# A change to a kernel

A Trainium2 kernel in Tile. Each change is traced through the code before it is run; then its result is given, and at the end why.

## The inputs

From the reference program:

~~~python
D_MODEL = 1024
BATCH = 1
SEQ = 512
DEPTH = 1
ROPE_THETA = 500000.0
POS_OFFSET_MAX = 4096
MLA_HEADS = 8
MLA_NOPE = 64
MLA_ROPE = 32
MLA_V = 64
Q_LORA = 256
KV_LORA = 128
ATTN_QBLOCK = 128
MOBA_HEADS = 8
MOBA_HD = 64
MOBA_ROT = MOBA_HD // 4
MOBA_BLOCK = 256
MOBA_TOPK = 3
MOBA_QCHUNK = 128
MIX_WIDTH = MLA_HEADS * MLA_V + MOBA_HEADS * MOBA_HD
IN_COLS = Q_LORA + KV_LORA + MLA_ROPE + 3 * MOBA_HEADS * MOBA_HD
N_EXPERTS = 32
MOE_TOPK = 4
D_FF = 1024
SWIGLU_LIMIT = 7.0
SWIGLU_ALPHA = 1.702
MOE_BLOCK = 128
DN_ALPHA = (2.0 * DEPTH) ** 0.25
DN_BETA = (8.0 * DEPTH) ** -0.25
kernel_name = 'hymba_mla_moba_gptoss_deepnorm'
~~~

The reference program's inputs, by name, type and shape:

~~~text
x: float32 [1, 512, 1024]
positions: int32 [1, 512]
w_in: float32 [1, 1024, 1952]
q_a_norm: float32 [1, 256]
w_q_b: float32 [1, 256, 768]
kv_a_norm: float32 [1, 128]
w_kv_b: float32 [1, 128, 1024]
w_o: float32 [1, 1024, 1024]
ln1_g: float32 [1, 1024]
ln1_b: float32 [1, 1024]
w_router: float32 [1, 1024, 32]
b_router: float32 [1, 32]
w_gate: float32 [1, 32, 1024, 1024]
b_gate: float32 [1, 32, 1024]
w_up: float32 [1, 32, 1024, 1024]
b_up: float32 [1, 32, 1024]
w_down: float32 [1, 32, 1024, 1024]
b_down: float32 [1, 32, 1024]
ln2_g: float32 [1, 1024]
ln2_b: float32 [1, 1024]
~~~

## The kernel

This version passes the check below. Parts that the changes do not touch are left out, as marked.

~~~python
import math
from contextlib import ExitStack
import numpy as np
import concourse.bass as bass
import concourse.tile as tile
from concourse import mybir
from concourse._compat import with_exitstack
F32 = mybir.dt.float32
F32R = mybir.dt.float32r
BF16 = mybir.dt.bfloat16
I32 = mybir.dt.int32
AF = mybir.ActivationFunctionType
ALU = mybir.AluOpType
AX = mybir.AxisListType
PSUM = bass.MemoryType.PSUM
DRAM = bass.MemoryType.DRAM
P = 128
T = 512
NT = T // P
D = 1024
KD = D // P
E = 32
FF = 1024
DN_ALPHA = 2.0 ** 0.25
# ... lines 25 to 27 left out
NBMAX = 64
# ... lines 29 to 38 left out
        off = sum(c.shape[1] for c in cols)
# ... lines 40 to 43 left out
    put("iota", np.tile(np.arange(T)[None, :], (P, 1)))
# ... lines 45 to 77 left out
def kernel_body(ctx: ExitStack, tc: tile.TileContext, a: dict, out: bass.AP, dbg=None):
    nc = tc.nc
    dbg = dbg or {}
    V, S, G, PE = nc.vector, nc.scalar, nc.gpsimd, nc.tensor
    cp = ctx.enter_context(tc.tile_pool(name="cp", bufs=1))
    ring = ctx.enter_context(tc.tile_pool(name="ring", bufs=8))
    dr = ctx.enter_context(tc.tile_pool(name="dr", bufs=1, space=DRAM))
    def rtile(name, dt=F32):
        return ring.tile([P, 4096], dt, tag="ring", name=name)
    NW = CONST.shape[1]
    x1d = dr.tile([T, D], F32, name="x1d")
# ... lines 89 to 92 left out
    xh, xl, xT, wQ, wK, wV, attnT, qmT, kmT = (k8(t_) for t_ in (hxh, hxl, hq, hat, hwk, hwv, hat, hq, hk))
# ... lines 94 to 97 left out
    wo = [t_.rearrange("p (k c) -> p k c", k=4) for t_ in (hwk, hwv)]
# ... lines 99 to 101 left out
    def C(name):
        o, n = _C[name]
        return cst[:, o:o + n]
# ... lines 105 to 107 left out
    identb, cmaskb, ustrb, onesb = (cstb[:, i, :] for i in range(4))
    epst = cp.tile([P, 3], F32, name="epst")
    dumm = epst[:, 2:3]
    tokc = cp.tile([P, NT - 1, 3], BF16, name="tokc")
# ... lines 112 to 126 left out
    ident = C("ident")
# ... lines 128 to 130 left out
    def bank(name):
        return pp.tile([P, 512], F32, tag="b", name=name)
    pE = tc.alloc_tile_pool(name="pE", bufs=1, side="right")
    qkT = pE.tile([P, 8, T], F32, name="qkT")
    vmo = pE.tile([P, NT, 512], F32, name="vmo")
    pB = tc.alloc_tile_pool(name="pB", bufs=1)
# ... lines 137 to 142 left out
    def proj_k(ps, k, h, l, n, ts_=range(NT)):
# ... lines 144 to 154 left out
        for dst, sh, off in ((sn, 0.0, 0.0), (cn, 0.25, math.pi / 2)):
# ... lines 156 to 170 left out
    sins = []
# ... lines 172 to 182 left out
    pjA = [bank(f"pjA{t}") for t in range(NT)]
    tq = trig()
# ... lines 185 to 192 left out
    class Proj:
# ... lines 194 to 198 left out
        def adv(self, n=1):
            for _ in range(n):
                next(self.steps, None)
        def split(self, g):
            if g >= 3 * KD or g in self.spl:
                return
            if g == 2 * KD:
                assert prep_done[0]
                nc.sync.dma_start(wV, a["wB"][2])
            w = (wQ, wK, wV)[g // KD]
            self.spl[g] = wsplit(w[:, g % KD, :], 512, f"s{g}")
# ... lines 210 to 232 left out
        def evac(self, ci, t, ps):
# ... lines 234 to 249 left out
            def tr():
                pt = bank(f"ptok{ci}_{t}")
# ... lines 252 to 255 left out
            self.pend.append(tr)
    pj = Proj()
    lat = pB.tile([P, NT, 416], F32, name="lat")
    latT = pB.tile([P, 3, T], F32, name="latT")
    junk = pB.tile([P, 256], BF16, name="junk")
    ss = pB.tile([P, 2, NT], F32, name="ss")
# ... lines 262 to 281 stand in the diff
    cA, sA = cs[:, 0, :, 0:16], cs[:, 1, :, 0:16]
# ... lines 283 to 289 stand in the diff
    G.tensor_tensor(krt[:, 3], kx1, sA, ALU.mult)
    G.tensor_tensor(kro[:, :, 0, 0:16], krt[:, 0], krt[:, 1], ALU.subtract)
    G.tensor_tensor(kro[:, :, 0, 16:32], krt[:, 2], krt[:, 3], ALU.add)
    G.tensor_copy(kro[:, :, 1:4, :], kro[:, :, 0:1, :].to_broadcast([P, NT, 3, 32]))
    for t in range(NT):
        pt = bank(f"plat{t}")
# ... lines 296 to 300 left out
    pt = bank("pkr")
# ... lines 302 to 307 left out
    for h in range(8):
        if h % 2 == 0:
            ps = bank(f"pkn{h}")
# ... lines 311 to 313 left out
        ps = bank(f"pqm{h}")
# ... lines 315 to 326 left out
        ps = bank(f"pvm{t}")
# ... lines 328 to 332 left out
    class Unit:
# ... lines 334 to 340 left out
        def scores(self):
            pr, i, n, pool, tg = self.pr, self.i, self.n, self.pool, self.tg
            mla = pr < 4
            qs = slice(i * P, (i + 1) * P)
            self.sc = sc = [bank(f"sc{tg}_{s}") for s in range(2)]
            for s in range(2):
                lo = 64 * s
                if mla:
                    PE.matmul(sc[s][:, :n], qmT[0:96, 2 * pr + s, qs], kmT[0:96, 2 * pr + s, :n],
                              start=True, stop=False)
                else:
                    PE.matmul(sc[s][:, :n], qkT[lo:lo + 64, pr - 4, qs], qkT[lo:lo + 64, pr, :n],
                              start=True, stop=False)
            for s in range(2):
                PE.matmul(sc[s][:, i * P:n], identb, cmaskb, start=False, stop=True)
            nmrs = pool.tile([P, 4], F32, tag="nm", name="nm" + tg, bufs=3)
            self.nm, self.rs = nmrs[:, 0:2], nmrs[:, 2:4]
            self.pb = pb0 if self.un % 2 else pool.tile([P, 2, T], F32, tag="pb", name="pb" + tg)
            for s in range(2):
                V.tensor_reduce(self.nm[:, s:s + 1], sc[s][:, :n], AX.X, ALU.max, negate=True)
            for s in range(2):
                S.activation(self.pb[:, s, :n], sc[s][:, :n], AF.Exp, bias=self.nm[:, s:s + 1], scale=1.0,
                             accum_out=self.rs[:, s:s + 1])
        def norm(self):
            n = self.n
            V.reciprocal(self.rs, self.rs)
            for s in range(2):
                V.tensor_scalar(self.pb[:, s, :n], self.pb[:, s, :n], self.rs[:, s:s + 1], None, ALU.mult)
        def trans(self):
            n, i = self.n, self.i
            self.PT = PTb[self.un % 2]
            for s in range(2):
                pt = bank(f"pt{self.tg}_{s}")
                for j in range(i + 1):
                    PE.transpose(pt[:, j * P:(j + 1) * P], self.pb[:, s, j * P:(j + 1) * P], ident)
                if s == 0:
                    V.tensor_copy(self.PT[:, s, 0:n], pt[:, 0:n])
                else:
                    S.copy(self.PT[:, s, 0:n], pt[:, 0:n])
        def av(self):
            pr, i = self.pr, self.i
            pv = bank("av" + self.tg)
            v, hh = (vml, pr) if pr < 4 else (vmo, pr - 4)
            for j in range(i + 1):
                for s in range(2):
                    c0 = (2 * hh + s) * 64
# ... lines 387 to 450 stand in the diff
    pB.release()
    accp = ctx.enter_context(tc.tile_pool(name="accp", bufs=1))
    acc = accp.tile([P, NT, D], F32, name="acc")
    RT = accp.tile([P, NT, 5, E], BF16, name="RT")
    PG = accp.tile([P, NT, 2 * E], F32, name="PG")
    TTr = accp.tile([P, T], F32R, name="TT")
    TT = TTr.bitcast(F32)
    psel = accp.tile([96, E], BF16, name="psel")
    ordi = accp.tile([1, E], I32, name="ordi")
    nbi = accp.tile([1, 1], I32, name="nbi")
    cnt = accp.tile([P, E + 1], F32, name="cnt")
    rank = accp.tile([P, 1], F32, name="rank")
    capc = accp.tile([P, 1], F32, name="capc")
    nbc = accp.tile([P, 1], F32, name="nbc")
# ... lines 465 to 470 stand in the diff
    lng = p2.tile([P, 2, D], F32, name="lng")
    wr = p2.tile([P, KD, E], F32, name="wr")
    bst = [acc[0:96, 2 + i, :] for i in range(2)]
# ... lines 474 to 479 stand in the diff
    nc.sync.dma_start(lng[:, 0, :], a["ln1_g"].partition_broadcast(P))
    nc.sync.dma_start(lng[:, 1, :], a["ln1_b"].partition_broadcast(P))
    nc.sync.dma_start(wr, a["w_router"])
    nc.sync.dma_start(br, a["b_router"].partition_broadcast(P))
    lnb = p2.tile([P, KD], F32, name="lnb")
    nc.sync.dma_start(lnb, a["ln1_bT"])
    load_acc(1)
    def wload(src, e, name, nchunk=1):
        sv = src[e].rearrange("o (p k) f -> p (o k f)", p=P)
        ts = []
        for h in range(2):
            w = rtile(f"{name}{h}")
            n = 4096 // nchunk
            for c in range(nchunk):
                nc.sync.dma_start(w[:, n * c:n * c + n], sv[:, 4096 * h + n * c:4096 * h + n * c + n])
            ts.append(w.rearrange("p (k f) -> p k f", k=4))
        return ts
    e0 = bass.ds(0, 1)
    early = [wload(a["w_gate"], e0, "wg0"), wload(a["w_up"], e0, "wu0")]
# ... lines 499 to 502 left out
    def bias_prep(i):
# ... lines 504 to 506 left out
        G.tensor_tensor(bs[64:96], bs[64:96], b3[64:96, i], ALU.subtract)
        yield
        S.copy(b3[32:64, i], bs[32:64])
        S.copy(b3[64:96, i], bs[64:96])
        G.tensor_tensor(bs[64:96], bs[64:96], b3[64:96, i], ALU.subtract)
        yield
# ... lines 513 to 524 stand in the diff
            PE.matmul(pb_[:, 0:E], lnb[:, k:k + 1].to_broadcast([P, P]), wr[:, k, :], start=(k == 0),
                      stop=(k == KD - 1))
        V.tensor_tensor(br, br, pb_[:, 0:E], ALU.add)
        V.tensor_scalar(sel32, iota[:, 0:E], C("eid"), None, ALU.is_equal)
    def gen_ln(t):
        z = acc[:, t, :]
        st = p2.tile([P, 2, 6], F32, tag="lnst", name=f"lnst{t}", bufs=2)
        mv = p2.tile([P, 2], F32, tag="lnmv", name=f"lnmv{t}", bufs=2)
        nb = p2.tile([P, 1], F32, tag="lnnb", name=f"lnnb{t}", bufs=2)
        for h in range(2):
            V.bn_stats(st[:, h, :], z[:, h * 512:(h + 1) * 512])
            if t == NT - 1:
                yield
        V.bn_aggr(mv, st)
        S.activation(nb, mv[:, 1:2], AF.Sqrt, scale=1.0, bias=epst[:, 1:2])
        yield
        for h in range(2):
            hs = slice(512 * h, 512 * h + 512)
# ... lines 543 to 554 stand in the diff
            V.scalar_tensor_tensor(x1[:, hs], z[:, hs], nb, lng[:, 1, hs], ALU.mult, ALU.add)
        nc.sync.dma_start(x1d[t * P:(t + 1) * P, :], x1)
        if "x1" in dbg:
            nc.sync.dma_start(dbg["x1"][t * P:(t + 1) * P, :], x1)
        yield
# ... lines 560 to 574 stand in the diff
        mi = p2.tile([P, 8], mybir.dt.uint32, tag="mi8", name=f"mi8{t}")
        tv = p2.tile([P, 4], F32, tag="tv", name=f"tv{t}")
        ts, nv0 = tsn[:, t, 0:1], tsn[:, t, 1:2]
        mif = p2.tile([P, 4], F32, tag="mif", name=f"mif{t}")
        eq = p2.tile([P, 4, E], F32, tag="eq", name=f"eq{t}")
        V.max(mx, lg)
# ... lines 581 to 592 stand in the diff
        V.tensor_tensor(eq, iota[:, 0:E].unsqueeze(1).to_broadcast([P, 4, E]),
                        mif.unsqueeze(2).to_broadcast([P, 4, E]), ALU.is_equal)
        V.tensor_reduce(maskd[:, t, 0, :], eq.rearrange("p k e -> p e k"), AX.X, ALU.max)
        V.tensor_scalar(nv0, mx[:, 0:1], -1.0, None, ALU.mult)
# ... lines 597 to 701 stand in the diff
    ip = p3.tile([P, 2], F32, name="ip")
    iz = p3.tile([P, 4], F32, name="iz")
    Yo = [z_.rearrange("p a b -> p (a b)").rearrange("p (a b) -> p a b", a=2) for z_ in Z]
    ipo = iz[:, 0:2]
    def bdown_load():
        b = p3.tile([P, D], F32, tag="xg", name="bds")[0:96]
# ... lines 708 to 710 left out
    def bdown_prep(b):
        S.copy(bd3, b)
        V.tensor_tensor(bd3[32:64], b[32:64], bd3[32:64].bitcast(F32), ALU.subtract)
# ... lines 714 to 730 left out
    def gather(n, ii, ix, large):
# ... lines 732 to 735 left out
        xg = p3.tile([P, D], F32, tag="xg", name=f"xg{n}")
        G.indirect_dma_start(out=xg[0:Cn], out_offset=None, in_=x1d,
                             in_offset=bass.IndirectOffsetOnAxis(ap=ii[0:Cn], axis=0))
        return xg
    def route_info(n, oh, rhs_t, large):
# ... lines 741 to 746 left out
        V.tensor_reduce(gt[:, 0:nx], xs[:, 0:nx, 2:5], AX.X, ALU.add)
        return ii, ix, gt
    def route(n, oh, rhs_t, large):
        ii, ix, gt = route_info(n, oh, rhs_t, large)
# ... lines 751 to 757 stand in the diff
            for j in range(4):
# ... lines 759 to 783 stand in the diff
                q = (c - lam) % 4
                PE.matmul(ps[32 * c:32 * c + 32, 0:256], ht[:, k, :], wd[k // 4][:, k % 4, q * 256:(q + 1) * 256],
                          start=(k == 0), stop=(k == KD - 1))
    def swi_g1(n, pgt, N):
        g = p3.tile([P, N], F32, tag=f"g{N}", name=f"g{n}")
        sg = p3.tile([P, 512], F32, tag="sg", name=f"sg{n}")[:, 0:N]
        V.tensor_scalar(g, pgt, 7.0, None, ALU.min)
        S.activation(sg, g, AF.Sigmoid, scale=1.702)
        return g, sg
    def swi_g2(g, sg):
        V.tensor_tensor(g, g, sg, ALU.mult)
    def swi_u(n, g, pup, N):
        u = p3.tile([P, 512], F32, tag="sg", name=f"u{n}") if N == 512 else \
            p3.tile([P, N], F32, tag=f"u{N}", name=f"u{n}")
# ... lines 798 to 800 left out
    class Combine:
        def __init__(self, pair, grp, t, first):
            self.pair, self.grp, self.t, self.first = pair, grp, t, first
        def prep(self):
            ts_ = slice(self.t * P, (self.t + 1) * P)
# ... lines 806 to 833 left out
        ts_ = slice(t * P, (t + 1) * P)
# ... lines 835 to 854 left out
        pt = ps_tr(f"pht{n}")
# ... lines 856 to 859 left out
    nop2 = lambda: None
    def step_small(n, par, xt, sel, wg, wu, wd, ix, gt, cbs, pre=nop2, mid=nop2):
# ... lines 862 to 866 left out
        g, sg = swi_g1(n, pg_, 512)
# ... lines 868 to 877 left out
        pu_ = ps_gu(f"pu{n}")
# ... lines 879 to 886 left out
            cbs[3].mm()
            cbs[3].add()
# ... lines 889 to 901 stand in the diff
        swi_g2(g, sg)
        mid()
        gz, sgz = swi_g1(f"z{n}", pgz[:, 0:256], 256)
        pu_ = ps_gu(f"pu{n}")
        puz = ps_gu(f"puz{n}")
# ... lines 907 to 912 stand in the diff
        hT = transpose_h(n, h)
        mat32(puz[:, 0:256], xt, wu, sel, b3[:, 1, :], range(KD - 1, KD))
        mid2()
        h32 = swi_u(f"z{n}", gz, puz[:, 0:256], 256)
        pd = ps_gu(f"pd{n}")
        mat64(pd, hT, wd, None, None, par, range(0, 4))
        hT3 = p3.tile([P, KD, 32], F32, tag="hT3", name=f"hT3{n}")
        pt = ps_tr(f"pht3{n}")
# ... lines 921 to 952 left out
        t2 = ob[:, 1152:1152 + NBMAX]
# ... lines 954 to 957 left out
        on = ob[0:32, 1700:1700 + P]
# ... lines 959 to 973 left out
        ps = ps_tr("ovs").rearrange("p a b -> p (a b)")
# ... lines 975 to 977 left out
        V.tensor_scalar(t2, ind, C("eid"), None, ALU.mult)
# ... lines 979 to 1029 left out
        wg = wload(a["w_gate"], es, f"wg{s}")
        us, ds = ([rtile(f"{n}{s}{h}") for h in range(2)] for n in ("wu", "wd"))
# ... lines 1032 to 1052 left out
    lam_of, nl = {}, 0
    for s in range(E):
        if LARGE[s]:
# ... lines 1056 to 1062 stand in the diff
        scr_off[0] += n
        return scr[0:rows, o:o + n]
    pbk = sct(2 * E)
    pcol = sct(E, E)
    def prep_counts():
        pc = bank("pc")
        for t in range(NT):
            PE.matmul(pc[:, 0:E], onesb, maskd[:, t, 0, :], start=(t == 0), stop=(t == NT - 1))
        for t in range(NT):
            PE.matmul(pc[:, E:E + 1], maskd[:, t].rearrange("p a e -> p (a e)"), onesb[:, 0:1],
                      start=(t == 0), stop=(t == NT - 1))
        ptt = bank("ptt")
        for t in range(NT):
            PE.transpose(ptt[:, t * P:(t + 1) * P], pg[:, t].rearrange("p a e -> p (a e)"), ident)
        V.tensor_copy(cnt, pc[:, 0:E + 1])
        krow = sct(E)
        kcol = sct(1)
        V.scalar_tensor_tensor(krow, cnt[:, 0:E], 32.0, C("keyrow"), ALU.mult, ALU.add)
        V.scalar_tensor_tensor(kcol, cnt[:, E:E + 1], 32.0, C("keycol"), ALU.mult, ALU.add)
        S.copy(TTr, ptt)
        gtj = sct(E)
        V.tensor_scalar(gtj, krow, kcol, None, ALU.is_gt)
        V.tensor_reduce(rank, gtj, AX.X, ALU.add)
        V.tensor_scalar(psel, C("seqrow")[0:96], rank[0:96], None, ALU.is_equal)
# ... lines 1087 to 1093 stand in the diff
        V.tensor_copy(ordi, po[0:1, 0:E])
        ppg = bank("ppg").rearrange("p (t c) -> p t c", t=NT)[:, :, 0:2 * E]
        for t in range(NT):
# ... lines 1097 to 1115 stand in the diff
        V.tensor_copy(nbb, nbc[0:E])
        V.tensor_scalar(memb, pl_, 0.0, None, ALU.is_ge)
        V.tensor_scalar(nonm, pl_, 0.0, None, ALU.is_lt)
    def late_pe():
        pn = bank("pn")
        PE.matmul(pn[0:1, 0:1], nbb, onesb[0:E, 0:1], start=True, stop=True)
        V.tensor_copy(nbi, pn[0:1, 0:1])
        pe = bank("plr")
        for t in range(NT):
            PE.matmul(pe[:, t:t + 1], ustrb, memb[:, t:t + 1], start=True, stop=(t == 0))
            for t2 in range(t):
# ... lines 1127 to 1133 stand in the diff
        V.tensor_tensor(off, tk_[:, 0:NT], tk_[:, NT:2 * NT], ALU.add)
        V.tensor_scalar(off, off, ex[:, NT:NT + 1], None, ALU.add)
        V.scalar_tensor_tensor(off, ex[:, 0:NT], -2.0, off, ALU.mult, ALU.add)
        V.tensor_tensor(off, off, nonm, ALU.mult)
        V.tensor_tensor(pl_, ex[:, 0:NT], off, ALU.add)
    outv = out.rearrange("t (h d) -> (t h) d", h=2)
    lnv = {}
    def ln2_stats(t):
        st = p3.tile([P, 2, 6], F32, tag="lnst", name=f"lnst2{t}", bufs=2)
        mv = p3.tile([P, 2], F32, tag="lnmv", name=f"lnmv2{t}", bufs=4)
        nb = p3.tile([P, 2], F32, tag="lnnb", name=f"lnnb2{t}", bufs=4)
# ... lines 1145 to 1149 left out
    def ln2_apply(t, mode, later=None):
        mv, nb = lnv[t]
# ... lines 1152 to 1154 left out
        for h in range(2):
            hs = slice(512 * h, 512 * h + 512)
# ... lines 1157 to 1185 left out
        g, sg = swi_g1(n, pg_, 512)
# ... lines 1187 to 1218 left out
        pu_ = ps_gu(f"pu{n}")
# ... lines 1220 to 1243 left out
        S.activation(sd, dl, AF.Sqrt, scale=1.0, bias=epst[:, 1:2])
# ... lines 1245 to 1248 left out
        G.indirect_dma_start(out=outv, out_offset=bass.IndirectOffsetOnAxis(ap=idx, axis=0), in_=res, in_offset=None)
# ... lines 1250 to 1252 left out
    def redo(nv):
# ... lines 1254 to 1257 left out
        for t in range(NT):
# ... lines 1259 to 1262 left out
            for c in range(2):
                av = acc[:, t, c * 512:(c + 1) * 512]
                V.scalar_tensor_tensor(av, av, oh[:, T + t:T + t + 1], cb[c], ALU.mult, ALU.add)
        overflow(nv)
        S.activation(dumm, epst[:, 0:1], AF.Sqrt)
        for t in range(NT):
            ln2_stats(t)
            ln2_apply(t, "AA")
# ... lines 1271 to 1277 stand in the diff
    ohs = {}
    for s in range(E):
        if s == 0:
            weights[1] = (next1[0], wload(a["w_up"], e1, "wu1"), wload(a["w_down"], e1, "wd1"))
        elif s + 2 < E:
# ... lines 1283 to 1286 left out
        wg, wu, wd = weights.pop(s)
        xg, ix, gt = routed.pop(s, (None, None, None))
        def ld(s=s):
# ... lines 1290 to 1293 left out
        def oh_(s=s):
            if s + 2 < E:
                ohs[s + 2] = roh(s + 2)
                if s + 2 == E - 1:
                    G.tensor_copy(ohf, ohs[s + 2][:, :, 0:64])
        lam = lam_of.get(s)
        args = (xts.pop(s), psel[:, s:s + 1], wg, wu, wd, ix, gt)
        if s == 0:
            def mid0():
# ... lines 1303 to 1312 stand in the diff
            if s == E - 2:
                ixp = ix
            step_small(s, s % 2, *args, queue, oh_, ld)
# ... lines 1316 to 1378 left out
~~~

## The check

Each version is built for the chip and then run in the instruction-level simulator with its race detector on. The run must end, and the outputs must be finite and agree with the reference within bounds. A version can fail by a data race, a semaphore race, a deadlock, NaN or inf, wrong values, a read of memory that it has not written, or a refusal by the build. The simulator fills memory that was never written with NaN and refuses most reads of bytes that still belong to an earlier tile. Tile gives a tile its slot at its first write; tiles of one tag take their slots in the order in which the code first writes them, while other ready work may be reordered; a deadlock over slots is found when the kernel is built.

## Change 1, to the kernel above

~~~diff
--- before.py
+++ after.py
@@ -262,20 +262,28 @@
     kro = pB.tile([P, NT, 4, 32], F32, name="kro")
     krt = pB.tile([P, 4, NT, 16], F32, name="krt")
     SC_A = 1.0 / math.sqrt(96.0)
+    def squares(*ts_):
+        for t in ts_:
+            S.activation(junk[:, 0:256], pjA[t][:, 0:256], AF.Square, accum_out=ss[:, 0, t:t + 1])
+            S.activation(junk[:, 0:128], pjA[t][:, 256:384], AF.Square, accum_out=ss[:, 1, t:t + 1])
     pj.split(0)
     pj.split(1)
+    next(tq, None)
+    pj.split(2)
     for _ in tq:
         pass
-    for dst in sins:
+    for dst in sins[:3]:
         S.activation(dst, dst, AF.Sin)
-    for t in range(NT):
-        S.activation(junk[:, 0:256], pjA[t][:, 0:256], AF.Square, accum_out=ss[:, 0, t:t + 1])
-        S.activation(junk[:, 0:128], pjA[t][:, 256:384], AF.Square, accum_out=ss[:, 1, t:t + 1])
+    pj.adv(4)
+    squares(0, 1)
+    S.activation(sins[3], sins[3], AF.Sin)
+    pj.adv(2)
+    squares(2, 3)
     S.activation(ss[:, 0, :], ss[:, 0, :], AF.Sqrt, scale=1.0 / 256, bias=epst[:, 0:1])
     S.activation(ss[:, 1, :], ss[:, 1, :], AF.Sqrt, scale=1.0 / 128, bias=epst[:, 0:1])
     for t in range(NT):
         S.copy(lat[:, t, 384:416], pjA[t][:, 384:416])
-    pj.adv(2)
+    pj.adv(1)
     V.reciprocal(ss, ss)
     V.tensor_scalar(ss[:, 0, :], ss[:, 0, :], SC_A, None, ALU.mult)
     kx1, kx2 = lat[:, :, 384:400], lat[:, :, 400:416]
@@ -283,7 +291,7 @@
     for t in range(NT):
         V.tensor_scalar(lat[:, t, 0:256], pjA[t][:, 0:256], ss[:, 0, t:t + 1], None, ALU.mult)
         V.tensor_scalar(lat[:, t, 256:384], pjA[t][:, 256:384], ss[:, 1, t:t + 1], None, ALU.mult)
-    pj.adv(3)
+    pj.adv(1)
     G.tensor_tensor(krt[:, 0], kx1, cA, ALU.mult)
     G.tensor_tensor(krt[:, 1], kx2, sA, ALU.mult)
     G.tensor_tensor(krt[:, 2], kx2, cA, ALU.mult)
@@ -387,64 +395,39 @@
                     PE.matmul(pv[64 * s:64 * s + 64, 0:P], v[:, j, c0:c0 + 64],
                               self.PT[:, s, j * P:(j + 1) * P], start=(j == 0), stop=(j == i))
             S.copy(attnT[:, pr, i * P:(i + 1) * P], pv[:, 0:P])
-            if pr >= 4:
-                moba_av[i] += 1
     pipe = [None, None]
-    def run_units(units, fill, flush=False):
-        for u in units + ([None, None] if flush else []):
+    def run_units(units, fill):
+        for u in units:
             p1, p2_ = pipe
-            if u is not None:
-                u.scores()
+            u.scores()
             if p1 is not None:
                 p1.trans()
             fill(u, 0)
             if p2_ is not None:
                 p2_.av()
-            if u is not None:
-                u.norm()
+            u.norm()
             fill(u, 1)
             pipe[:] = [u, p1]
     seqB = [(pr, i) for i in range(NT) for pr in range(4)] + [(pr, 0) for pr in range(4, 8)]
-    mix_pos = [0]
     mixps = {}
-    moba_av = [0] * NT
-    mix_seq = [(0, k) for k in range(KD)] + [(1, k) for k in range(4)] + [(NT - 1, k) for k in range(4)]
-    mix_seq += [(1, k) for k in range(4, KD)] + [(2, k) for k in range(KD)] + [(NT - 1, 4)]
-    def mix_step():
-        if mix_pos[0] == len(mix_seq):
-            return False
-        t, k = mix_seq[mix_pos[0]]
-        if k >= 4 and moba_av[t] < 4:
-            return False
-        mix_pos[0] += 1
-        last = t == NT - 1
-        if k == 0 or (last and k == 4):
-            mixps[t] = [bank(f"mx{t}{k}{h}") for h in range(2)]
+    def mix(t, k):
+        if k == 0:
+            mixps[t] = [bank(f"mx{t}{h}") for h in range(2)]
         ps = mixps[t]
-        ts_ = slice(t * P, (t + 1) * P)
         for h in range(2):
             hs = slice(512 * h, 512 * h + 512)
-            for kk in range(4, KD) if last and k >= 4 else (k,):
-                PE.matmul(ps[h], attnT[:, kk, ts_], wo[kk // 4][:, kk % 4, hs],
-                          start=(kk == 0 or (last and kk == 4)), stop=(kk == KD - 1 or (last and kk == 3)))
-            if last and k >= 4:
-                z = acc[:, t, hs]
-                V.tensor_tensor(z, z, ps[h], ALU.add)
-                ln3(h)
-            elif k == KD - 1 or (last and k == 3):
+            PE.matmul(ps[h], attnT[:, k, t * P:(t + 1) * P], wo[k // 4][:, k % 4, hs], start=(k == 0),
+                      stop=(k == KD - 1))
+            if k == KD - 1:
                 z = acc[:, t, hs]
                 V.scalar_tensor_tensor(z, z, DN_ALPHA, ps[h], ALU.mult, ALU.add)
-        return True
-    def mix_to(n):
-        while mix_pos[0] < n and mix_step():
-            pass
     def bfill(u, w):
         if u.pr >= 4 or u.i == 3:
             pj.adv(100)
             while pj.pend:
                 pj.pend.pop(0)()
-            if u.pr >= 4 and w:
-                mix_to(min(3, u.pr - 3))
+            if u.pr >= 4 and w and u.pr < 7:
+                mix(0, u.pr - 4)
         else:
             pj.adv(1)
     run_units([Unit(pr, i, pB) for pr, i in seqB], bfill)
@@ -465,6 +448,9 @@
     b3 = accp.tile([96, 2, FF], BF16, name="b3")
     br = accp.tile([P, E], F32, name="br")
     tsn = accp.tile([P, NT, 2], F32, name="tsn")
+    xgA = accp.tile([P, KD, 96], F32, name="xgA")
+    v0 = accp.tile([P, 6], F32, name="v0")
+    sel0 = accp.tile([96, 1], BF16, name="sel0")
     maskd = accp.tile([P, NT, 4, E], BF16, name="maskd")
     pg = accp.tile([P, NT, 4, E], F32, name="pg")
     p2 = tc.alloc_tile_pool(name="p2", bufs=1)
@@ -474,6 +460,31 @@
     for i, nm_ in enumerate(("b_gate", "b_up")):
         for r in range(3):
             nc.sync.dma_start(bst[i][32 * r:32 * r + 32, :], a[nm_])
+    def ps_gu(name):
+        return bank(name)
+    def ps_tr(name):
+        return bank(name).rearrange("p (a b) -> p a b", a=4)
+    def ps_cb(name):
+        return [bank(f"{name}c{c}") for c in range(2)]
+    def mat64(ps, xt, w, sel, brow, rot=0, ks=range(KD), st=True):
+        for k in ks:
+            for c in range(2):
+                hf = c ^ rot
+                PE.matmul(ps[64 * c:64 * c + 64, :], xt[:, k, 0:64], w[k // 4][:, k % 4, hf * 512:(hf + 1) * 512],
+                          start=(st and k == 0), stop=(k == KD - 1 and brow is None))
+        if brow is not None and ks[-1] == KD - 1:
+            for c in range(2):
+                PE.matmul(ps[64 * c:64 * c + 64, :], sel.to_broadcast([96, 64]), brow[:, c * 512:(c + 1) * 512],
+                          start=False, stop=True)
+    def mat32(o, xt, w, sel, brow, ks=range(KD)):
+        for k in ks:
+            for c in range(4):
+                PE.matmul(o[32 * c:32 * c + 32, :], xt[:, k, 64:96], w[k // 4][:, k % 4, c * 256:(c + 1) * 256],
+                          start=(k == 0), stop=False)
+        if ks[-1] == KD - 1:
+            for c in range(4):
+                PE.matmul(o[32 * c:32 * c + 32, :], sel.to_broadcast([96, 32]), brow[:, c * 256:(c + 1) * 256],
+                          start=False, stop=True)
     def load_acc(t):
         nc.sync.dma_start(acc[:, t, :], a["x"][t * P:(t + 1) * P, :])
     load_acc(0)
@@ -513,12 +524,13 @@
         S.copy(b3[64:96, i], bs[64:96])
         yield
     iota = C("iota")
-    oh0 = [qkT[:, t, 0:48].bitcast(BF16) for t in range(NT - 1)]
-    ohx = qkT[:, NT - 1, 0:96]
-    sel32 = qkT[:, 0, 96:128]
-    m0 = qkT[:, 1, 96:97].bitcast(BF16)[:, 0:1]
-    p0 = qkT[:, 1, 100:101]
-    x1s = {}
+    oh0 = p2.tile([P, NT - 1, 64], BF16, name="oh0")
+    ohx = p2.tile([P, 32], F32, name="ohx")
+    sel32 = p2.tile([P, E], F32, name="sel32")
+    m0 = p2.tile([P, 1], BF16, name="m0")
+    p0 = v0[:, 5:6]
+    x1T = qkT[:, 0:4, 0:2 * P]
+    x1s, shb = {}, {}
     def router_const():
         pb_ = bank("prc")
         for k in range(KD):
@@ -543,12 +555,11 @@
             V.scalar_tensor_tensor(z[:, hs], z[:, hs], mv[:, 0:1], lng[:, 0, hs], ALU.subtract, ALU.mult)
         V.reciprocal(nb, nb)
         yield
-        x1T = p2.tile([P, KD, P], F32, tag="x1T", name=f"x1T{t}")
         for h in range(2):
             pt = bank(f"x1p{t}{h}").rearrange("p (j q) -> p j q", j=4)
             for j in range(4):
                 PE.transpose(pt[:, j, :], z[:, (4 * h + j) * P:(4 * h + j + 1) * P], ident)
-            S.copy(x1T[:, 4 * h:4 * h + 4, :], pt)
+            S.copy(x1T[:, 2 * h:2 * h + 2, :], pt.rearrange("p (r j) q -> p r (j q)", r=2))
         x1 = x1s[t] = p2.tile([P, D], F32, tag="x1", name=f"x1_{t}")
         for h in range(2):
             hs = slice(512 * h, 512 * h + 512)
@@ -560,15 +571,16 @@
         pl = bank(f"pl{t}")
         for k in range(KD):
             c = k % 4
-            PE.matmul(pl[32 * c:32 * c + 32, 0:P], wr[:, k, :], x1T[:, k, :], start=(k < 4), stop=(k >= 4))
-        ls = x1T[:, 0, :]
+            PE.matmul(pl[32 * c:32 * c + 32, 0:P], wr[:, k, :], x1T[:, k // 2, k % 2 * P:k % 2 * P + P], start=(k < 4), stop=(k >= 4))
+        ls = x1T[:, 0, 0:P]
         V.tensor_copy(ls, pl[:, 0:P])
         S.activation(z, x1, AF.Copy, scale=DN_ALPHA)
         yield
-        pl2 = bank(f"pl2{t}")
-        PE.matmul(pl2[:, 0:E], ls, sel32, start=True, stop=True)
+        sh = shb[t] = bank(f"pl2{t}")
+        pl2 = sh[:, 256:256 + E]
+        PE.matmul(pl2, ls, sel32, start=True, stop=True)
         lg = p2.tile([P, E], F32, tag="lg", name=f"lg{t}")
-        V.scalar_tensor_tensor(lg, pl2[:, 0:E], nb, br, ALU.mult, ALU.add)
+        V.scalar_tensor_tensor(lg, pl2, nb, br, ALU.mult, ALU.add)
         if "lg" in dbg:
             nc.sync.dma_start(dbg["lg"][:, t, :], lg)
         mx = p2.tile([P, 8], F32, tag="mx8", name=f"mx8{t}")
@@ -581,12 +593,10 @@
         if t == NT - 1:
             V.tensor_tensor(m0, lg[:, 0:1], mx[:, 3:4], ALU.is_ge)
             yield
-            ppx0 = bank("ppx0")
-            PE.matmul(ppx0[:, 0:1], ustrb, m0, start=True, stop=False)
-            for t2 in range(t):
-                PE.matmul(ppx0[:, 0:1], onesb, maskd[:, t2, 0, 0:1], start=False, stop=(t2 == t - 1))
-            V.scalar_tensor_tensor(p0, ppx0[:, 0:1], 1.0, m0, ALU.add, ALU.mult)
-            V.tensor_scalar(ohx, iota[:, 1:97], p0, None, ALU.is_equal)
+            ppx0 = sh[:, 300:301]
+            PE.matmul(ppx0, ustrb, m0, start=True, stop=True)
+            V.scalar_tensor_tensor(p0, ppx0, 1.0, m0, ALU.add, ALU.mult)
+            V.tensor_scalar(ohx, iota[:, 1:33], p0, None, ALU.is_equal)
             yield
         V.max_index(mi, mx, lg)
         V.tensor_copy(mif, mi[:, 0:4])
@@ -597,105 +607,149 @@
         S.activation(tv, mx[:, 0:4], AF.Exp, bias=nv0, scale=1.0, accum_out=ts)
         S.activation(pg[:, t, 1, :], lg, AF.Exp, bias=nv0, scale=1.0)
         yield
-        ppx = bank(f"ppx{t}")
-        PE.matmul(ppx[:, 0:E], ustrb, maskd[:, t, 0, :], start=True, stop=(t == 0))
+        ppx = sh[:, 320:320 + E]
+        PE.matmul(ppx, ustrb, maskd[:, t, 0, :], start=True, stop=(t == 0))
         for t2 in range(t):
-            PE.matmul(ppx[:, 0:E], onesb, maskd[:, t2, 0, :], start=False, stop=(t2 == t - 1))
-        V.scalar_tensor_tensor(pg[:, t, 3, :], ppx[:, 0:E], 1.0, maskd[:, t, 0, :], ALU.add, ALU.mult)
+            PE.matmul(ppx, onesb, maskd[:, t2, 0, :], start=False, stop=(t2 == t - 1))
+        V.scalar_tensor_tensor(pg[:, t, 3, :], ppx, 1.0, maskd[:, t, 0, :], ALU.add, ALU.mult)
         if t < NT - 1:
-            V.tensor_scalar(oh0[t], iota[:, 1:97], pg[:, t, 3, 0:1], None, ALU.is_equal)
+            V.tensor_scalar(oh0[:, t, :], iota[:, 1:65], pg[:, t, 3, 0:1], None, ALU.is_equal)
         if t == NT - 2:
             yield
         V.tensor_scalar(pg[:, t, 3, :], pg[:, t, 3, :], -1.0, None, ALU.add)
+        pos0, va, vb = pg[:, t, 3, 0:1], v0[:, 2:3], v0[:, 3:4]
+        if t < NT - 1:
+            V.tensor_scalar(va, pos0, 64.0, 32.0, ALU.is_ge, ALU.mult)
+            V.tensor_tensor(pos0, pos0, va, ALU.add)
+        else:
+            V.tensor_scalar(va, p0, 33.0, v0[:, 1:2], ALU.is_ge, ALU.mult)
+            V.tensor_scalar(vb, p0, 0.5, 64.0, ALU.is_ge, ALU.mult)
+            V.scalar_tensor_tensor(va, va, p0, vb, ALU.add, ALU.add)
+            V.tensor_scalar(pos0, va, -1.0, None, ALU.add)
         V.tensor_copy(maskd[:, t, 1:4, :], maskd[:, t, 0:1, :].to_broadcast([P, 3, E]))
         V.reciprocal(ts, ts)
         V.scalar_tensor_tensor(pg[:, t, 0, :], pg[:, t, 1, :], ts, maskd[:, t, 0, :], ALU.mult, ALU.mult)
         V.tensor_copy(pg[:, t, 1:3, :], pg[:, t, 0:1, :].to_broadcast([P, 2, E]))
         yield
     lns = [gen_ln(t) for t in range(NT)]
-    def ln3(h):
-        next(lns[NT - 1])
     bq = (x_ for i in range(2) for x_ in bias_prep(i))
-    MIX_AT = [[4, 5, 6, 7, 8, 9, 10, 11], [12, 13, 14, 18, 20, 21, 22, 23], [24, 24, 24, 27, 28, 28, 28, 28]]
-    LN_AT = {(1, 5): 0, (1, 7): 0, (2, 0): 0, (2, 1): 0, (2, 3): 0,
-             (2, 5): 1, (2, 7): 1, (3, 0): 1, (3, 1): 1, (3, 3): 1,
-             (3, 5): 2, (3, 6): 2, (3, 7): 2}
+    wd0 = []
+    wdv = a["w_down"][e0].rearrange("o (p k) f -> p (o k f)", p=P)
+    e1 = bass.ds(1, 1)
+    w64 = bank
+    def load_d0(h):
+        wd0.append(rtile(f"wd0{h}"))
+        nc.sync.dma_start(wd0[h], wdv[:, 4096 * h:4096 * h + 4096])
+    def ln(t, n=1):
+        for _ in range(n):
+            next(lns[t])
+    def act_1_7():
+        for _ in bq:
+            pass
+        load_acc(2)
+        load_acc(3)
+    FILL = {
+        (1, 0): [(mix, 0, 3)], (1, 1): [(mix, 0, 4)], (1, 2): [(mix, 0, 5)],
+        (1, 3): [(mix, 0, 6), (mix, 0, 7), (ln, 0)], (1, 4): [(mix, 1, 0)], (1, 5): [(mix, 1, 1), (ln, 0)],
+        (1, 6): [(router_const,), (mix, 1, 2)], (1, 7): [(mix, 1, 3), (ln, 0), (act_1_7,)],
+        (2, 0): [(mix, 1, 4), (ln, 0)], (2, 1): [(mix, 1, 5), (ln, 0)], (2, 2): [(mix, 1, 6)],
+        (2, 3): [(mix, 1, 7), (ln, 1), (ln, 0)], (2, 4): [(mix, 2, 0)], (2, 5): [(mix, 2, 1), (ln, 1)],
+        (2, 6): [(mix, 2, 2)], (2, 7): [(mix, 2, 3), (ln, 1)],
+        (3, 0): [(mix, 2, 4), (ln, 1)], (3, 1): [(mix, 2, 5), (ln, 1)], (3, 2): [(mix, 2, 6)],
+        (3, 3): [(mix, 2, 7), (ln, 2), (ln, 1)], (3, 4): [(ln, 2)], (3, 5): [(mix, 3, 0), (ln, 2)],
+        (3, 6): [(mix, 3, 1), (ln, 2)], (3, 7): [(mix, 3, 2), (ln, 2)],
+    }
+    def run_fill(fs):
+        for f, *args_ in fs:
+            f(*args_)
     def cfill(u, w):
-        if u is None:
-            if w == 0:
-                next(lns[2])
-            return
         q = 2 * (u.pr - 4) + w
-        mix_to(MIX_AT[u.i - 1][q])
         if u.i == 1:
-            if q == 6:
-                router_const()
             next(bq, None)
-            if q == 7:
-                for _ in bq:
-                    pass
-                load_acc(2)
-                load_acc(3)
-        t = LN_AT.get((u.i, q))
-        if t is not None:
-            next(lns[t], None)
-            if (u.i, q) in ((1, 5), (2, 5), (3, 5)):
-                next(lns[t], None)
-    run_units([Unit(pr, i, p2) for i in range(1, NT) for pr in range(4, 8)], cfill, True)
+        run_fill(FILL[u.i, q])
+    run_units([Unit(pr, i, p2) for i in range(1, NT) for pr in range(4, 8)], cfill)
     def gather_early():
         px0 = bank("px0")
         for t in range(NT - 1):
-            PE.matmul(px0[0:96, 0:3], oh0[t], tokc[:, t, :], start=(t == 0), stop=(t == NT - 2))
-        i0 = p2.tile([96, 2], F32, name="i0")
-        ii0 = p2.tile([96, 1], I32, name="ii0")
-        V.tensor_reduce(i0[:, 0:1], px0[0:96, 0:2], AX.X, ALU.add)
-        V.tensor_copy(ii0, i0[:, 0:1])
-        V.tensor_copy(i0[:, 1:2], px0[0:96, 2:3])
-        xg0 = p2.tile([P, 2, T], F32, tag="pb", name="xg0").rearrange("p a b -> p (a b)")
-        G.indirect_dma_start(out=xg0[0:96], out_offset=None, in_=x1d[0:(NT - 1) * P, :],
+            PE.matmul(px0[0:64, 0:2], oh0[:, t, :], tokc[:, t, 0:2], start=(t == 0), stop=(t == NT - 2))
+        for t in range(NT - 1):
+            PE.matmul(px0[:, 8:9], onesb, maskd[:, t, 0, 0:1], start=(t == 0), stop=(t == NT - 2))
+        i0 = p2.tile([64, 1], F32, name="i0")
+        ii0 = p2.tile([64, 1], I32, name="ii0")
+        V.tensor_reduce(i0, px0[0:64, 0:2], AX.X, ALU.add)
+        V.tensor_copy(ii0, i0)
+        xg = p2.tile([P, 2, T], F32, tag="pb", name="xg0").rearrange("p a b -> p (a b)")
+        G.indirect_dma_start(out=xg[0:64], out_offset=None, in_=x1d[0:(NT - 1) * P, :],
                              in_offset=bass.IndirectOffsetOnAxis(ap=ii0, axis=0))
-        return xg0, i0
-    xg0, i0 = gather_early()
+        V.tensor_copy(v0[:, 0:1], px0[:, 8:9])
+        V.tensor_scalar(v0[:, 1:2], v0[:, 0:1], -64.0, 0.0, ALU.add, ALU.max)
+        return xg
+    def rows64(xg):
+        xv = xg.rearrange("n (p k) -> n k p", k=KD)
+        for h in range(2):
+            pt = ps_tr(f"pxg0{h}")
+            for j in range(4):
+                PE.transpose(pt[:, j, 0:64], xv[0:64, 4 * h + j, :], ident[0:64, 0:64])
+            if h == 0:
+                S.copy(xgA[:, 0:4, 0:64], pt[:, :, 0:64])
+            else:
+                V.tensor_copy(xgA[:, 4:8, 0:64], pt[:, :, 0:64])
+    u7, u6 = pipe
+    mix(3, 3)
+    load_d0(0)
+    u7.trans()
+    ln(2)
+    xg0 = gather_early()
+    mix(3, 4)
+    u6.av()
     for _ in lns[2]:
         pass
-    early.append(wload(a["w_down"], e0, "wd0"))
+    mix(3, 5)
+    u7.av()
+    load_d0(1)
+    early.append([t_.rearrange("p (k f) -> p k f", k=4) for t_ in wd0])
     S.activation(dumm, epst[:, 0:1], AF.Sqrt)
-    S.activation(xg0[0:96], xg0[0:96], AF.Copy, scale=i0[:, 1:2])
     if "attnT" in dbg:
         nc.sync.dma_start(dbg["attnT"], attnT)
-    mix_to(KD * NT)
-    e1 = bass.ds(1, 1)
-    x0v = xg0.rearrange("n (p k) -> n k p", k=KD)
-    pxg = [bank(f"pxg0{h}").rearrange("p (a b) -> p a b", a=4) for h in range(2)]
-    for k in range(KD):
-        PE.matmul(pxg[k // 4][:, k % 4, 0:96], x0v[0:96, k, :], ident[0:96, 0:96], start=(k % 4 == 0),
-                  stop=False)
-    next(lns[3])
-    next(lns[3])
+    rows64(xg0)
+    for h in range(2):
+        hs = slice(512 * h, 512 * h + 512)
+        ps = mixps[3][h]
+        for k in (6, 7):
+            PE.matmul(ps, attnT[:, k, 3 * P:4 * P], wo[1][:, k % 4, hs], start=False, stop=(k == 7))
+        z = acc[:, 3, hs]
+        V.scalar_tensor_tensor(z, z, DN_ALPHA, ps, ALU.mult, ALU.add)
+        ln(3)
+    V.tensor_scalar(sel0, C("eid")[0:96], 0.0, None, ALU.is_equal)
+    pg0 = bank("pg0")
+    def g64(*ks):
+        mat64(pg0, xgA, early[0], sel0, b3[:, 0, :], ks=ks)
+    ln(3, 2)
+    S.activation(dumm, epst[:, 0:1], AF.Exp)
     G.tensor_copy(RT[:, :, 0, :], tk[:, 0:NT].unsqueeze(2).to_broadcast([P, NT, E]))
     G.tensor_copy(RT[:, :, 1, :], tk[:, NT:].unsqueeze(2).to_broadcast([P, NT, E]))
-    next(lns[3])
+    g64(0, 1, 2)
+    ln(3)
     next1 = [wload(a["w_gate"], e1, "wg1")]
-    next(lns[3])
+    g64(3)
+    ln(3)
+    g64(4)
+    ln(3)
+    g64(5)
+    ln(3)
+    g64(6)
     x3v = x1s[NT - 1].rearrange("n (p k) -> n k p", k=KD)
-    next(lns[3])
-    next(lns[3])
+    px3 = shb[NT - 1]
     for k in range(KD):
-        PE.matmul(pxg[k // 4][:, k % 4, 0:96], x3v[:, k, :], ohx, start=False, stop=(k % 4 == 3))
+        PE.matmul(px3[:, 32 * k:32 * k + 32], x3v[:, k, :], ohx, start=(k == 0), stop=(k == KD - 1))
+    S.copy(xgA[:, :, 64:96], px3[:, 0:256].rearrange("p (k n) -> p k n", k=KD))
+    g64(7)
     for _ in lns[3]:
         pass
     p2.release()
     pE.release()
     p3 = ctx.enter_context(tc.tile_pool(name="p3", bufs=1))
-    xgT0 = p3.tile([P, KD, 96], F32, tag="xgT", name="xgT0", bufs=2)
-    for h in range(2):
-        S.copy(xgT0[:, 4 * h:4 * h + 4, :], pxg[h][:, :, 0:96])
-    def ps_gu(name):
-        return bank(name)
-    def ps_tr(name):
-        return bank(name).rearrange("p (a b) -> p a b", a=4)
-    def ps_cb(name):
-        return [bank(f"{name}c{c}") for c in range(2)]
+    xgB = p3.tile([P, KD, 96], F32, name="xgB")
     bd3 = p3.tile([96, D], F32R, name="bd3")
     Y = [p3.tile([P, 2, 512], F32R, name=f"Y{i}") for i in range(2)]
     Z = [p3.tile([P, 4, 256], F32R, name=f"Z{i}") for i in range(2)]
@@ -751,7 +805,7 @@
         return gather(n, ii, ix, large), ix, gt
     def load_x(n, xg, large):
         Cn = 96 if large else 64
-        xgT = p3.tile([P, KD, 96], F32, tag="xgT", name=f"xgT{n}", bufs=2)
+        xgT = (xgA, xgB)[n % 2]
         xv = xg.rearrange("n (p k) -> n k p", k=KD)
         for h in range(2):
             pt = ps_tr(f"pxg{n}{h}")
@@ -759,25 +813,6 @@
                 PE.transpose(pt[:, j, 0:Cn], xv[0:Cn, 4 * h + j, :], ident[0:Cn, 0:Cn])
             S.copy(xgT[:, 4 * h:4 * h + 4, 0:Cn], pt[:, :, 0:Cn])
         return xgT
-    def mat64(ps, xt, w, sel, brow, rot=0, ks=range(KD), st=True):
-        for k in ks:
-            for c in range(2):
-                hf = c ^ rot
-                PE.matmul(ps[64 * c:64 * c + 64, :], xt[:, k, 0:64], w[k // 4][:, k % 4, hf * 512:(hf + 1) * 512],
-                          start=(st and k == 0), stop=(k == KD - 1 and brow is None))
-        if brow is not None and ks[-1] == KD - 1:
-            for c in range(2):
-                PE.matmul(ps[64 * c:64 * c + 64, :], sel.to_broadcast([96, 64]), brow[:, c * 512:(c + 1) * 512],
-                          start=False, stop=True)
-    def mat32(o, xt, w, sel, brow, ks=range(KD)):
-        for k in ks:
-            for c in range(4):
-                PE.matmul(o[32 * c:32 * c + 32, :], xt[:, k, 64:96], w[k // 4][:, k % 4, c * 256:(c + 1) * 256],
-                          start=(k == 0), stop=False)
-        if ks[-1] == KD - 1:
-            for c in range(4):
-                PE.matmul(o[32 * c:32 * c + 32, :], sel.to_broadcast([96, 32]), brow[:, c * 256:(c + 1) * 256],
-                          start=False, stop=True)
     def matd32(ps, ht, wd, lam, ks):
         for k in ks:
             for c in range(4):
@@ -889,13 +924,12 @@
         pd = ps_gu(f"pd{n}")
         mat64(pd, hT, wd, None, None, par)
         emit_y(pd, ix, gt, par, Y, ip)
-    def step_large(n, par, lam, xt, sel, wg, wu, wd, ig, pre, mid, mid2, h0=nop2, mid3=nop2, mid4=nop2, end=nop2):
+    def step_large(n, par, lam, xt, sel, wg, wu, wd, ig, pre, mid, mid2, mid3=nop2, mid4=nop2, end=nop2):
         pre()
         pg_ = ps_gu(f"pg{n}")
         pgz = ps_gu(f"pgz{n}")
         mat64(pg_, xt, wg, sel, b3[:, 0, :], ks=range(0, 4))
         mat32(pgz[:, 0:256], xt, wg, sel, b3[:, 0, :], range(0, 4))
-        h0()
         mat64(pg_, xt, wg, sel, b3[:, 0, :], ks=range(4, KD))
         g, sg = swi_g1(n, pg_, 512)
         mat32(pgz[:, 0:256], xt, wg, sel, b3[:, 0, :], range(4, KD))
@@ -907,6 +941,8 @@
         mat64(pu_, xt, wu, sel, b3[:, 1, :], ks=range(0, 4))
         mat32(puz[:, 0:256], xt, wu, sel, b3[:, 1, :], range(0, 4))
         mat64(pu_, xt, wu, sel, b3[:, 1, :], ks=range(4, KD))
+        large_tail(n, par, lam, xt, sel, g, gz, sgz, pu_, puz, wu, wd, ig, mid2, mid3, mid4, end)
+    def large_tail(n, par, lam, xt, sel, g, gz, sgz, pu_, puz, wu, wd, ig, mid2, mid3, mid4, end):
         swi_g2(gz, sgz)
         h = swi_u(n, g, pu_, 512)
         mat32(puz[:, 0:256], xt, wu, sel, b3[:, 1, :], range(4, KD - 1))
@@ -1056,7 +1092,7 @@
             lam_of[s] = nl
             nl += 1
     bds = bdown_load()
-    scr = p3.tile([P, KD, 96], F32, tag="xgT", name="scr", bufs=2).rearrange("p a b -> p (a b)")
+    scr = xgB.rearrange("p a b -> p (a b)")
     scr_off = [0]
     def sct(n, rows=P):
         o = scr_off[0]
@@ -1087,7 +1123,6 @@
         V.tensor_scalar(pcol, C("seqrow")[0:E], rank[0:E], None, ALU.is_equal)
         V.tensor_scalar(pbk, C("seqblk"), rank, None, ALU.is_equal)
         V.tensor_tensor(TTr[64:96], ptt[64:96], TT[64:96], ALU.subtract)
-        bdown_prep(bds)
     def prep_tables():
         po = bank("po")
         PE.matmul(po[0:1, 0:E], C("eid")[0:E, :], pcol, start=True, stop=True)
@@ -1097,19 +1132,28 @@
             PE.matmul(ppg[:, t, :], TT[:, t * P:(t + 1) * P], pbk, start=True, stop=True)
         V.tensor_copy(PG, ppg)
         gs = PG[:, :, E:2 * E]
-        gr = p3.tile([P, NT, E], F32, tag="g256", name="gr")
+        gr = sct(NT * E).rearrange("p (t e) -> p t e", t=NT)
         V.tensor_copy(RT[:, :, 2, :], gs)
         V.tensor_tensor(gr, gs, RT[:, :, 2, :], ALU.subtract)
         V.tensor_copy(RT[:, :, 3, :], gr)
         V.tensor_tensor(gr, gr, RT[:, :, 3, :], ALU.subtract)
         V.tensor_copy(RT[:, :, 4, :], gr)
     pl_ = PG[:, :, E - 1]
-    nonm, memb, nbb = sct(NT), sct(NT // 2).bitcast(BF16), sct(1, E).bitcast(BF16)[:, 0:1]
+    lp = p3.tile([P, 20], F32, name="lp")
+    nonm, memb, nbb = lp[:, 0:4], lp[:, 4:6].bitcast(BF16), lp[0:E, 6:7].bitcast(BF16)[:, 0:1]
     def late_prep():
         V.tensor_scalar(capc, rank, float(NLARGE), 32.0, ALU.is_lt, ALU.mult)
         V.tensor_scalar(capc, capc, 64.0, None, ALU.add)
         ov = sct(1)
         V.tensor_tensor(ov, cnt[:, E:E + 1], capc, ALU.subtract)
+        d0, e0m = sct(1), sct(1)
+        V.tensor_tensor(d0, cnt[:, 0:1], v0[:, 0:1], ALU.subtract)
+        V.tensor_scalar(d0, d0, -32.0, 0.0, ALU.add, ALU.max)
+        V.tensor_tensor(d0, d0, v0[:, 1:2], ALU.add)
+        V.tensor_tensor(d0, d0, cnt[:, 0:1], ALU.subtract)
+        V.tensor_scalar(e0m, C("eid"), 0.0, None, ALU.is_equal)
+        V.tensor_scalar(d0, d0, 96.0, e0m, ALU.add, ALU.mult)
+        V.tensor_tensor(ov, ov, d0, ALU.add)
         nbj = sct(8)
         V.tensor_scalar(nbj, C("j64"), ov, None, ALU.is_lt)
         V.tensor_reduce(nbc, nbj, AX.X, ALU.add)
@@ -1127,7 +1171,7 @@
                 PE.matmul(pe[:, t:t + 1], onesb, memb[:, t2:t2 + 1], start=False, stop=(t2 == t - 1))
         for t in range(NT):
             PE.matmul(pe[:, 8:9], onesb, memb[:, t:t + 1], start=(t == 0), stop=(t == NT - 1))
-        ex, off = sct(NT + 1), sct(NT)
+        ex, off = lp[:, 8:8 + NT + 1], lp[:, 16:20]
         tk_ = C("tokid")
         V.tensor_copy(ex[:, 0:NT], pe[:, 0:NT])
         V.tensor_copy(ex[:, NT:NT + 1], pe[:, 8:9])
@@ -1271,7 +1315,7 @@
     ohf = p3.tile([P, NT, 64], F32, name="ohf")
     routed = {}
     weights = {0: early}
-    xts = {0: xgT0}
+    xts = {0: xgA}
     ig0 = []
     queue = []
     grp_ready = []
@@ -1303,10 +1347,21 @@
                 routed[1] = rstep(1, roh(1))
                 ohs[0] = roh(0)
             def mid30():
+                bdown_prep(bds)
                 ig0.extend(route_info(0, ohs.pop(0), lambda t: RT[:, t, :, 0], True))
                 late_prep()
                 oh_()
-            step_large(s, 0, 0, *args[:5], ig0, nop2, prep_tables, mid0, prep_counts, mid30, ld, late_pe)
+            pu_, puz, pgz = ps_gu("pu0"), ps_gu("puz0"), ps_gu("pgz0")
+            mat64(pu_, xgA, wu, sel0, b3[:, 1, :], ks=range(0, 2))
+            mat32(pgz[:, 0:256], xgA, wg, sel0, b3[:, 0, :])
+            g, sg = swi_g1(0, pg0, 512)
+            prep_counts()
+            mat64(pu_, xgA, wu, sel0, b3[:, 1, :], ks=range(2, KD))
+            swi_g2(g, sg)
+            gz, sgz = swi_g1("z0", pgz[:, 0:256], 256)
+            prep_tables()
+            mat32(puz[:, 0:256], xgA, wu, sel0, b3[:, 1, :], range(0, 4))
+            large_tail(0, 0, 0, xgA, sel0, g, gz, sgz, pu_, puz, wu, wd, ig0, mid0, mid30, ld, late_pe)
         elif s == E - 1:
             step_last(*args)
         elif lam is None:
~~~

### Trace

1. Hunks in order.
- Front: a third `pj.split(2)`; Sin and Square split into pieces; `pj.adv` moved to 4+2+1+1.
- `mix(t,k)` replaces `mix_seq`; `mixps` holds two banks.
- accp gains `xgA`, `v0`, `sel0`; the mat helpers move up.
- `x1T` becomes `qkT[:, 0:4, 0:2 * P]`; `oh0`, `ohx`, `sel32`, `m0` become p2 tiles.
- `shb[t]` is one bank for pl2, ppx0, ppx and px3; expert 0 gets new slot numbers.
- The `FILL` table, a hand-written drain, and `rows64`/`g64` before p3.
- `xgT` slots become `xgA`/`xgB`; scratch is in `xgB`; `lp` is added; `bdown_prep` moves to `mid30`; `large_tail` is split off.

2. Front. Previously 2+3 projection steps ran here, now 8. The four `pjA` banks plus the projection banks were already live together at the old `pj.adv(2)`. `sins[3]` gets its Sin after step 4, and steps 5 to 8 follow it. `squares(0,1)` and `squares(2,3)` fill all columns of `ss` before both Sqrt lines. The length of `sins`, the slots of `wsplit` and the place where `prep_done[0]` is set are left out. If `wsplit` had two slots, the third split could wait while the PE consumes the first.

3. Does `mix` read attnT before `av` writes it? For (0,7): unit (7,0) is last in seqB. In run (5,1) it is p2_, and its av stands between the fills. `(1,3)` is that run's second fill, so order holds. (0,6): av in run (4,1), earlier. (1,6) at (2,2): unit (6,1) av in run (4,2), earlier. (1,7) at (2,3): av in run (5,2) before fill 1. (2,7) at (3,3) is alike. Row 3: after the loop `pipe` is [(7,3),(6,3)]. (5,3) av ran in the last trip; `u6.av()` precedes the k=6 matmuls and `u7.av()` precedes k=7. `u6.trans()` ran in the last trip. `mix(3,...)` starts at k=0, and the final loop stops at k=7. All rows get eight contributions.

4. Does `x1T` destroy live queries? It covers q of tokens 0 to 255, pairs 4 to 7; keys are in `qkT[:, 4:8]`. First write: ln(0) step 3 at (1,7), after the scores of (7,1), the last reader of columns 128:256. Units with i=2 and 3 read columns 256 and up. Reuse over t: `ls` of t=0 is read at (2,1), t=1 writes at (2,7); `ls` of t=1 is read at (3,1), t=2 writes at (3,5) and is read at (3,7); t=3 comes after the drain. The layout agrees: `(r j)` puts block 4h+2r+j at `[2h+r, j*128]`, and the router reads `[k // 2, k % 2 * P]`. Closed.

5. Generator counts. t=0,1: six nexts each, all of stats, apply, x1T, pl, pl2, ppx. t=2: five in FILL, then `ln(2)`. Since the signature is `ln(t, n=1)`, that is one step and reaches `oh0[:, 2, :]` before gather_early. t=3: two stats, `ln(3, 2)` for Sqrt and apply, then x1T, pl, m0, ohx. `ohx` exists before px3.

6. Bank sharing in `sh`, t=3: pl2 at 256:288, ppx0 at 300, px3 at 0:256, ppx at 320:352. The Trainium skill's PSUM page says that `first_mm` clears the bank's bits over the written quadrants, not its data. pl2 and ppx0 are single matmuls. px3 starts at k=0; k=1 finds cleared bits and overwrites 32:64; k=7 likewise at 224:256. ppx opens its group afterwards: it is traced in the `for _ in lns[3]` loop, behind the px3 matmuls. For the bits alone, a ppx start among the px3 matmuls would harm nothing, as each writes its own columns. In px0 the second group starts after the first has its three matmuls, and the data stay. Closed.

7. Expert 0 slots. Tiles 0 to 2: position 0..63 stays, 64 becomes 96. Tile 3: p0=1 gives 1+64-1=64; p0=32 gives 95; p0=33 with c=74 gives 10+33+64-1=106, following 96..105. A nonmember gives -1. `oh0` uses pos+1 against iota 1..64 before the shift, so the gathered rows agree. Overflow: ov = cnt-96+(over-cnt+96) = over. `v0[:, 1:2]` is written in gather_early, before tile 3 reads it.

Empty slots 0..63 now hold token 0 unmasked. Is that safe? Row index 0 is finite, and tile 3 is no longer added into those columns; the gate from the one-hot of `RT` is zero there. `emit_y` itself is left out.

8. `xgA` before reads: 0:64 by `rows64` before `g64(0, 1, 2)`; 64:96 by `S.copy` from px3 before the mat32 calls. `xg0` rows 64+ are neither written nor read. `g64(7)` has `ks[-1] == KD - 1`, so it adds the bias; `sel0` selects rows 0, 32 and 64 if `eid` is p%32, as `sel32` suggests; `b3` is finished before `act_1_7`. pu0: ks 0..1, then 2..7; puz0: 0..3, then 4..6 and 7 in the tail. Each starts once.

9. Scratch in `xgB`: 64+32+32+1+32+128+11 = 300 of 768 columns. load_x(1) also writes `xgB`, in `ld`, passed as mid4. The last scratch use is `late_prep` in mid3; `late_pe`, passed as end, uses only `lp`: 0:4, 4:6, 6, 8:13, 16:20, disjoint. Closed.

10. Slot of tag "xg": `bds` and `xg1` share it. Previously `bdown_prep` ran in prep_counts; now it is in `mid30`, after `mid0` gathers xg1. With one slot the gather waits for release of bds, hence for ACT and DVE work written later. Does that work wait for xg1? The printed lines read only `b` and `bd3`; the reader of xg1 is load_x(1) in `ld`, later still. The prep work can be scheduled ahead of the gather, so no cycle is visible. Lines 714 to 730 are left out.

11. Banks in step 0: pg0, pu0, puz0, pgz0 are four; pc and ptt make six; pgz0 ends before po and ppg. Ring: wg0, wu0, wd0 and wg1 are eight tiles; `load_d0(0)` follows `mix(3, 3)`, the last reader of `wo[0]`. A waiting DMA there depends on no later sync DMA: `mix` and `av` need none.

12. Space: p2 drops 4096 bytes and gains under 1 KiB, accp gains about 3.1 KiB; with p3, two 3 KiB buffers replace two, plus small tiles. Growth is small. The mixed immediate and pointer scalars lie in SBUF. The caller of `step_large` without `h0` is left out.

13. Weighing. No printed line yields a certain fault. The riskiest new access is the `x1T` overlay on `qkT`, closed by (1,7) standing after the scores of (7,1). Remaining doubt: the moved `bdown_prep` and unseen callers of `load_x`, `step_large` and `prep_done`. The forecast is a pass.

Verdict before the run: it passes the check (chance of passing: 72 in 100).

### Result

The version passed the check.

## Why change 1 passed

A near version deadlocked:

~~~text
DeadlockException: Deadlock detected!
Tile gr_2594 (needed by I-2596, InstTensorTensor from kernel.py::1129) is waiting for a slot of tag 'g256' of pool 'p3' (bufs=1); all of that tag's slots are held by gz0_2581.
Tile wd11_2493 (needed by I-2494, InstDMACopy from kernel.py::497) is waiting for a slot of tag 'ring' of pool 'ring' (bufs=8); all of that tag's slots are held by wd00_2261, wd01_2329, wd10_2491, wg10_2395, wg11_2397, wu01_1606, wu10_2487, wu11_2489.
If the tiles on a line above must be live at the same time, raise bufs= for their tag or give some of them another tag.
  line 1421, in kernel: with _tile.TileContext(nc) as tc:
~~~

From that version to this one (the hunks that bear on the fault; 11 others are left out):

~~~diff
--- before.py
+++ after.py
@@ -1125,5 +1133,5 @@
         V.tensor_copy(PG, ppg)
         gs = PG[:, :, E:2 * E]
-        gr = p3.tile([P, NT, E], F32, tag="g256", name="gr")
+        gr = sct(NT * E).rearrange("p (t e) -> p t e", t=NT)
         V.tensor_copy(RT[:, :, 2, :], gs)
         V.tensor_tensor(gr, gs, RT[:, :, 2, :], ALU.subtract)
~~~

The change computes expert 0's `gz` before it calls `prep_tables()`. The tile `gz` has tag `g256`, from `tag=f"g{N}"` with N=256. The last printed call that takes it, `h32 = swi_u(f"z{n}", gz, ...)`, stands in `large_tail` after `mid2()`, which is `mid0`.

The line that keeps this order right is `gr = sct(NT * E).rearrange(...)`: the table temporary lies in `xgB` scratch and needs no `g256` slot.

In the near version it was `p3.tile([P, NT, E], F32, tag="g256", name="gr")`. The message gives the rule: one slot, `gr_2594` waiting, `gz0_2581` holding. `gr` must be done before `RT` is complete, and `mid0` calls `rstep(1, roh(1))` before that last use of `gz`; the body of `rstep` is left out, but `mid30` routes from `RT`, so `rstep` likely does too.

Which later instruction tied `gz`'s release to `gr` is not named. The routing inside `mid0` is a candidate, but it does not by itself explain why `wu01_1606` was still held: in the version that passed, every printed matmul of expert 0 on `wu` stands before `mid2()`. The second line, `wd11_2493`, is likely the consequence: held `wu01_1606`, `wd00_2261` and `wd01_2329` still await expert 0's matmuls.

The kernel before the change also had `gr` in `g256`. It was protected by order: `step_large` called `mid()`, which for expert 0 was `prep_tables`, before `gz, sgz = swi_g1(...)`. The near version got no program, so nothing reached a chip.

The trace in hindsight. The forecast was right. 

The deciding place was only half seen. Step 9 recounts to 64+32+32+1+32+128+11 = 300 of 768 columns, and the 128 is `gr`, but no step asked why `gr` left tag `g256` or who holds that slot after `gz` moved ahead of `prep_tables()`. Step 11 counted PSUM banks and ring tiles only. Step 13 named the `x1T` overlay as riskiest instead.

The pass settles, for the check, the doubts over the third `pj.split`, the moved `bdown_prep` and the callers of `step_large`. Steps 2, 7, 10 and 12 leaned on left-out lines, as did step 9 for the body of `ld`; step 8 guessed `eid` from `sel32`.

To carry over. When a change moves the first write of a single-slot tile ahead of a helper call, list every tile of the same tag that the helper writes, and check that the moved tile's last access neither depends, directly or through other work, on the helper's write of such a tile nor is held up behind that write on its engine.
